# A change to a kernel

A Trainium2 kernel in Tile. Each change is traced through the code before it is run; then its result is given, and at the end why.

## The inputs

From the reference program:

~~~python
D_MODEL = 1024
BATCH = 1
SEQ = 256
DEPTH = 1
CHUNK = 64
Q_BLOCK = 128
EPS = 1e-6
MLA_HEADS = 8
MLA_NOPE = 64
MLA_ROPE = 32
MLA_QK = MLA_NOPE + MLA_ROPE
MLA_V = 64
MLA_Q_LORA = 384
MLA_KV_LORA = 256
ROPE_THETA = 10000.0
DIFF_HEADS = 4
DIFF_HEAD_DIM = 64
DIFF_V = 2 * DIFF_HEAD_DIM
REL_BUCKETS = 32
REL_MAX_DIST = 128
MIX_WIDTH = MLA_HEADS * MLA_V + DIFF_HEADS * DIFF_V
IN_WIDTHS = (MLA_Q_LORA, MLA_KV_LORA, MLA_ROPE,
             DIFF_HEADS * 2 * DIFF_HEAD_DIM, DIFF_HEADS * 2 * DIFF_HEAD_DIM, DIFF_HEADS * DIFF_V)
IN_WIDTH = sum(IN_WIDTHS)
IN_SPLITS = np.cumsum(IN_WIDTHS)[:-1].tolist()
N_GROUPS = 4
EXPERTS_PER_GROUP = 4
N_EXPERTS = N_GROUPS * EXPERTS_PER_GROUP
TOP_K = 2
D_EXPERT = 512
DEPTH_2 = 2
N_META = 16
CHUNK_2 = 128
PAD = CHUNK_2 - N_META
CONV_A_WIDTH = D_MODEL
CONV_A_K = 3
SSD_HEAD_DIM = 64
SSD_HEADS = D_MODEL // SSD_HEAD_DIM
SSD_INNER = SSD_HEADS * SSD_HEAD_DIM
SSD_GROUPS = 4
SSD_STATE = 128
SSD_CONV_K = 4
RET_HEADS = 4
def setup_inputs(seed=0):
    out = dict(first_inputs(seed))
    for name, value in second_inputs(seed + 1).items():
        if name != "x":
            out[name + "_2"] = value
    return out
def setup_inputs(seed=0):
    import zlib
    import numpy as np
    out = dict(_drawn_inputs(seed))
    spreads = {}
    factors = {'mla_cq_g': 8.0,
     'mla_ckv_g': 3.457,
     'mla_q_g': 7.144,
     'mla_k_g': 6.988,
     'diff_q_g': 4.896,
     'diff_k_g': 6.652,
     'b_rg': 22.204,
     'b_re': 45.457,
     'ssd_conv_b_2': 2.92,
     'ssd_norm_2': 31.898,
     'norm_ffn_post_2': 3.184,
     'diff_subln_g': 3.257,
     'norm_mix_post_2': 2.767}
    for name, (base, spread) in spreads.items():
        noise = np.random.default_rng([zlib.crc32(name.encode()), seed]).standard_normal(out[name].shape)
        drawn = base * np.exp(spread * noise) if base else spread * noise
        out[name] = __import__('jax').numpy.asarray(drawn.astype(out[name].dtype))
    for name, factor in factors.items():
        out[name] = (out[name] * factor).astype(out[name].dtype)
    return out
~~~

## The kernel

This version passes the check below. Parts that the changes do not touch are left out, as marked.

~~~python
import math
from contextlib import ExitStack
import numpy as np
import concourse.bass as bass
import concourse.bacc as bacc
import concourse.tile as tile
from concourse import mybir
from concourse._compat import with_exitstack
from concourse.bass_utils import run_bass_kernel_spmd as _run
F32 = mybir.dt.float32
F32R = mybir.dt.float32r
BF16 = mybir.dt.bfloat16
# ... lines 13 to 16 left out
P = 128
D = 1024
KD = D // P
SEQ = 256
META = 16
# ... lines 22 to 27 left out
def _chunks(w, per):
    k, f = w.shape
    kt, mt = k // P, f // P
    a = w.reshape(kt, P, mt // per, per, P).transpose(2, 1, 3, 0, 4)
    return np.ascontiguousarray(a).reshape(mt // per, P, per * kt * P)
def _rowsets(w, per):
    k, f = w.shape
    a = w.reshape(k // P // per, per, P, f).transpose(0, 2, 1, 3)
    return np.ascontiguousarray(a).reshape(k // P // per, P, per * f)
def _cols(v):
    return np.ascontiguousarray(v.reshape(-1, P).T)
# ... lines 39 to 42 left out
C1 = {}
C2 = {}
CC = {}
def _pack_cols(parts, index):
    at = 0
    out = []
    for name, a in parts:
        assert a.shape[0] == P and a.ndim == 2, name
        index[name] = (at, a.shape[1])
        at += a.shape[1]
        out.append(a)
    return np.ascontiguousarray(np.concatenate(out, axis=1))
def _rows(a, n=P):
    r = np.zeros((n, a.shape[1]), a.dtype)
    r[: a.shape[0]] = a
    return r
def _consts():
    p = np.arange(P)
    f32 = np.float32
    ident = np.eye(P, dtype=f32)
    tri = (p[:, None] <= p[None, :]).astype(f32)
    uinc = -(p[:, None] >= p[None, :]).astype(f32)
    blk64 = (p[:, None] // 64 == p[None, :] // 64).astype(f32)
    u32 = np.where((p[:, None] // 32 == p[None, :] // 32) & (p[:, None] >= p[None, :]), -1.0, 0.0).astype(f32)
    o96 = np.broadcast_to((p[:, None] < 96), (P, P)).astype(f32)
    o96b = np.broadcast_to(((p[:, None] + 64) % P < 96), (P, P)).astype(f32)
# ... lines 69 to 71 left out
    m_c = np.where((np.arange(16)[None, :] <= (p % 32)[:, None]) | ((p % 32)[:, None] >= META), NEG, 0.0).astype(f32)
    half = np.where((p[:, None] < 64) & (p[None, :] >= 64), NEG, 0.0).astype(f32)
    m_att = np.concatenate([half, zero, half], axis=1)
    inv = (np.float32(10000.0) ** (-np.arange(16, dtype=f32) / f32(16))).astype(f32)
    z64, h64 = np.zeros(64, f32), np.full(64, math.pi / 2, f32)
# ... lines 77 to 79 left out
    s32 = np.concatenate([-np.ones(16, f32), np.ones(16, f32)])
    k_sg = np.concatenate([np.ones(64, f32), s32, s32])
    trig = np.stack([k_inv, k_ph, k_sg], axis=1)
    ysum = (p[:, None] % 64 == p[None, :] % 64).astype(f32)
    lo = [0, 1, 2, 3, 4, 5, 6, 7, 8, 12, 16, 23, 32, 46, 64, 91]
    thr = [-1e9] + [float(-(lo[16 - j] - 1)) for j in range(1, 16)] + [float(lo[j - 15]) for j in range(16, 31)] + [1e9]
    val = [15 - j for j in range(16)] + [j + 1 for j in range(16, 31)]
    step = np.zeros((32, P), f32)
    for ki in range(4):
        for j in range(31):
            step[val[j], ki * 32 + j] += 1.0
            if j:
                step[val[j - 1], ki * 32 + j] -= 1.0
    thrc = np.tile(np.array(thr, f32), 4)[:, None]
    kblk = (p[:, None] // 32 == np.arange(4)[None, :]).astype(f32)
    first4 = np.broadcast_to(np.array([4.0, 3.0, 2.0, 1.0], f32)[None, :], (P, 4))
# ... lines 96 to 103 stand in the diff
    cosr, sinr = np.cos(ang).astype(f32), np.sin(ang).astype(f32)
    dec = []
    for h in range(4):
        lg = np.log(1.0 - 2.0 ** (-5.0 - h))
        c = np.arange(T2)
        full = np.where(c[None, :] >= p[:, None], np.exp(lg * np.maximum(c[None, :] - p[:, None], 0)), 0.0) / 16.0
        dec.append(full.astype(f32))
# ... lines 111 to 117 stand in the diff
    o["xT"] = np.ascontiguousarray(f["x"][0].T.reshape(KD, P, SEQ).transpose(1, 0, 2))
    o["cv"] = _cols(f["c"][0])
    o["metaT"] = np.ascontiguousarray(f["meta_2"].T.reshape(KD, P, META).transpose(1, 0, 2))
    pos = f["positions"][0].astype(np.int32) if f["positions"].dtype != np.int32 else f["positions"][0]
# ... lines 122 to 146 stand in the diff
    per = []
    for l in range(2):
        q = []
        for n, nm in (("nmp", "norm_mix_pre_2"), ("nmo", "norm_mix_post_2"), ("nfp", "norm_ffn_pre_2"),
                      ("nfo", "norm_ffn_post_2"), ("ssdn", "ssd_norm_2"), ("cb", "ssd_conv_b_2")):
            q.append((n, _cols(f[nm][l])))
        for t in range(3):
            q.append((f"ca{t}", _cols(f["conv_a_2"][l, t])))
        for t in range(4):
            q.append((f"cw{t}", _cols(f["ssd_conv_w_2"][l, t])))
        q.append(("dsk", np.ascontiguousarray(np.repeat(f["ssd_d_2"][l], 64).reshape(8, P).T)))
        q.append(("dtb", _rows(f["ssd_dt_bias_2"][l][:, None])))
        q.append(("alog", _rows(f["ssd_a_log_2"][l][:, None])))
        o7 = 3 * D + D + 2048
        q.append(("wdt", f["w_in_2"][l][:, o7:o7 + 16].reshape(KD, P, 16).transpose(1, 0, 2).reshape(P, KD * 16)))
        per.append(_pack_cols(q, C2))
    o["cl"] = np.ascontiguousarray(np.stack(per))
    o["w_ada"] = _chunks(f["w_ada"][0], 2)
    wi = f["w_in"][0]
    cq, ckv = wi[:, :384], wi[:, 384:640]
    kpe, dq, dk, dv = wi[:, 640:672], wi[:, 672:1184], wi[:, 1184:1696], wi[:, 1696:2208]
    def mix(*ws):
        return np.stack([a.reshape(D, -1, P) for a in ws], axis=2).reshape(D, -1)
    o["w_in"] = _chunks(np.concatenate([cq, ckv, kpe[:, KPE], mix(dq, dk)], axis=1), 2)
# ... lines 171 to 182 left out
    for l in range(2):
        w = f["w_in_2"][l]
        at = np.cumsum([0, D, D, D, D, 2 * D, 16, D, D, D, D, D, D, D, 4 * D])
        ab, ac, ax, z, xbc, _, rq, rk, rv, rg, sq, sk, sv, gt = [w[:, at[j]:at[j + 1]] for j in range(14)]
        o[f"sb{l}"] = _chunks(np.concatenate([sv, mix(sq, sk)], axis=1), 2)
        def heads(*ws):
            return np.concatenate([a.reshape(D, 4, -1) for a in ws], axis=2).reshape(D, -1)
        o[f"ret{l}"] = _chunks(np.concatenate([rv, heads(rq, rk, rg)], axis=1), 2)
        o[f"ssd{l}"] = _chunks(heads(xbc[:, :D], xbc[:, D:D + 512], xbc[:, D + 512:], z), 2)
        o[f"cv{l}"] = _chunks(mix(ac, ax, ab), 2)
        o[f"gu{l}"] = np.concatenate([
            _chunks(mix(gt[:, n * D:(n + 1) * D], f["w_branch_2"][l, n]), 2) for n in (1, 3, 0, 2)], axis=0)
# ... lines 195 to 198 left out
        for n, (a, b) in enumerate(((0, 8), (8, 16), (16, 22))):
            o[f"fo{l}_{n}"] = np.ascontiguousarray(fo[:, :, :, a:b]).reshape(4, P, 2 * (b - a) * P)
    return o
@with_exitstack
def kernel_body(ctx, tc, a, out, dbg=None):
    nc = tc.nc
    ET = mybir.EngineType
    PS = bass.MemoryType.PSUM
    const = ctx.enter_context(tc.tile_pool(name="const", bufs=1))
    wp = ctx.enter_context(tc.tile_pool(name="wp", bufs=3))
    sp = ctx.enter_context(tc.tile_pool(name="sp", bufs=3))
    hp = ctx.enter_context(tc.tile_pool(name="hp", bufs=1))
    mp = ctx.enter_context(tc.tile_pool(name="mp", bufs=1))
    act = nc.scalar.activation
    V = nc.vector
    def mm(o, l, r, start, stop):
        nc.tensor.matmul(o, l, r, start=start, stop=stop, skip_group_check=True)
    def stt(o, in0, s, in1, op0, op1):
        V.scalar_tensor_tensor(o, in0, s, in1, op0, op1)
    def show(name, ap):
        if dbg is not None and name in dbg:
            nc.sync.dma_start(dbg[name], ap)
    hm_ = {tag: hp.tile([P, KD, T2], F32, name=tag, tag=tag) for tag in ("h", "m")}
    def hold(tag):
        return hm_[tag]
    def raw_in(src, w=2048):
        raw = wp.tile([P, 2048], F32, name="raw", tag="raw")
        nc.sync.dma_start(raw[:, :w], src)
        return raw
    def split(s, n_el, pool=None):
        wh = (pool or sp).tile([P, 1024], F32R, name="wh", tag="wh")
        wl = (pool or sp).tile([P, 1024], F32R, name="wl", tag="wl")
        act(wh[:, :n_el], s, AF.Copy)
        V.tensor_sub(wl[:, :n_el], s, wh[:, :n_el].bitcast(F32))
        return wh, wl
    def wstream(src, kt, per, n, first=None):
        unit = max(1, 8 // kt)
        def units():
            for ci in range(n):
                raw = first if ci == 0 and first is not None else raw_in(src[ci], per * kt * P)
                for u in range(0, per, unit):
                    nu = min(unit, per - u)
                    n_el = nu * kt * P
                    yield nu, split(raw[:, u * kt * P:u * kt * P + n_el], n_el)
        def wk(w_, m):
            return lambda k: w_[:, (m * kt + k) * P:(m * kt + k + 1) * P]
        for nu, (wh, wl) in units():
            for m in range(nu):
                yield wk(wh, m), wk(wl, m)
    def acc_fm(ps, wh, wl, kt, xh, xl, k0=0, start=True, stop=True, cols=None):
        c = cols or slice(0, P)
        for k in range(kt):
            mm(ps, wh(k)[:, c], xh[k0 + k], start and k == 0, False)
            mm(ps, wh(k)[:, c], xl[k0 + k], False, False)
        for k in range(kt):
            mm(ps, wl(k)[:, c], xh[k0 + k], False, stop and k == kt - 1)
    def tok_rows(pss, src, per, xh, xl):
        kt = len(xh)
        for c in range(kt // per):
            raw = raw_in(src[c], per * 512)
            for u in range(per // 2):
                wh, wl = split(raw[:, u * 1024:(u + 1) * 1024], 1024)
                for i in range(2):
                    k, f = c * per + u * 2 + i, slice(i * 512, i * 512 + 512)
                    for j, ps in enumerate(pss):
                        t = slice(j * P, (j + 1) * P)
                        mm(ps, xh[k][:, t], wh[:, f], k == 0, False)
                        mm(ps, xh[k][:, t], wl[:, f], False, False)
                        mm(ps, xl[k][:, t], wh[:, f], False, k == kt - 1)
# ... lines 268 to 274 stand in the diff
    nc.gpsimd.memset(nones, -1.0)
# ... lines 276 to 282 stand in the diff
            lo = pool.tile([P, T2], F32R, name=tag, tag=tag)[:, :w]
            act(hi, src, AF.Copy)
            V.tensor_sub(lo, src, hi.bitcast(F32))
            return hi, lo
        return f
    def mk_rstd(scr):
        def f(ps, w, n, parts=P):
            r = scr(w, parts)
            act(r, ps, AF.Ln, scale=1.0 / n, bias=eps[:parts])
            act(r, r, AF.Exp, scale=-0.5)
            return r
        return f
    def sigm(scr, ps, w, eng=None):
        e = scr(w)
        act(e, ps, AF.Exp, scale=-1.0)
        (eng or V).tensor_scalar(e, e, 1e18, 1.0, ALU.min, ALU.add)
        act(e, e, AF.Ln)
        act(e, e, AF.Exp, scale=-1.0)
        return e
    mod = mp.tile([P, 48], F32, name="mod")
    cs = mp.tile([P, 8], F32, name="cs")
    cls = []
    for l in range(2):
        cl = mp.tile([P, a["cl"].shape[2]], F32, name=f"cl{l}")
        cls.append(cl)
    gate = mp.tile([P, 2, 16], F32, name="gate")
    sel = mp.tile([P, 2, 16], F32, name="sel")
    cnt = mp.tile([1, 1], I32, name="cnt")
    x1 = []
    moe = ExitStack()
    hm = moe.enter_context(tc.tile_pool(name="hm", bufs=1))
    def hbig(n):
        return hm.tile([P, 1024], F32R, name=f"hb{n}", tag=f"hb{n}")
    front = ExitStack()
    fp = front.enter_context(tc.tile_pool(name="fp", bufs=1))
    fs = front.enter_context(tc.tile_pool(name="fs", bufs=8))
    fw = front.enter_context(tc.tile_pool(name="fw", bufs=2))
    f2 = front.enter_context(tc.tile_pool(name="f2", bufs=4))
    ff = front.enter_context(tc.tile_pool(name="ff", bufs=6))
    fb = front.enter_context(tc.tile_pool(name="fb", bufs=4))
    fa = front.enter_context(tc.tile_pool(name="fa", bufs=2))
    pg = front.enter_context(tc.tile_pool(name="pg", bufs=2, space=PS))
    py = front.enter_context(tc.tile_pool(name="py", bufs=4, space=PS))
    pn = front.enter_context(tc.tile_pool(name="pn", bufs=1, space=PS))
    pb = front.enter_context(tc.tile_pool(name="pb", bufs=1, space=PS))
    def scr(w, parts=P):
        return fs.tile([P, 384], F32, name="s", tag="s")[:parts, :w]
    def fsc(w, parts=P):
        return ff.tile([P, SEQ], F32, name="f", tag="f")[:parts, :w]
    def keep(tag, w=SEQ, dt=F32):
        return fp.tile([P, w], dt, name=tag, tag=tag)
    def psg(w=512):
        return pg.tile([P, 512], F32, name="g", tag="g")[:, :w]
    def psy(w=512):
        return py.tile([P, 512], F32, name="y", tag="y")[:, :w]
    def psn(w=512):
        return pn.tile([P, 512], F32, name="n", tag="n")[:, :w]
    def psb(w=512):
        return pb.tile([P, 512], F32, name="b", tag="b")[:, :w]
    def khilo(tag, src, w=SEQ, big=None):
        t = keep(big or tag, 2 * w, F32R)
        hi, lo = t[:, :w], t[:, w:]
        act(hi, src, AF.Copy)
        V.tensor_sub(lo, src, hi.bitcast(F32))
        return hi, lo
    def sumsq(srcs, w, sc_, lhs=None):
        ps = psn(w)
        for n, s in enumerate(srcs):
            q = sc_(w)
            act(q, s, AF.Square)
            mm(ps, lhs if lhs is not None else ones, q, n == 0, n == len(srcs) - 1)
        return ps
# ... lines 355 to 416 stand in the diff
            yield from g
    def take(g, n):
        for _ in range(n):
# ... lines 420 to 521 stand in the diff
        pss = [psy(), psy()]
        yield from tok_rows(pss, a["w_dv"], 4, hh, hl)
        for j in range(2):
            act(dvt[j], pss[j], AF.Copy)
        for m in range(4):
            for lst, col, nm in ((dqs, "dqg", "dq"), (dks, "dkg", "dk")):
                ps = psg(SEQ)
                acc_fm(ps, *next(st), KD, hh, hl)
                r = rstd_f(sumsq([ps], SEQ, fsc, k1("blk64")), SEQ, 64)
                t = keep(f"{nm}{m}")
                stt(t, ps, k1(col), r, ALU.mult, ALU.mult)
                lst.append(t)
                yield
    dproj = diff_proj()
    cqs, ckvs = [], []
    for m in range(5):
        ps = psg(SEQ)
        acc_fm(ps, *next(st), KD, hh, hl)
        t = keep(f"cqkv{m}")
        act(t, ps, AF.Copy)
        take(biases, 2)
        (cqs if m < 3 else ckvs).append(t)
    def normed(tag, ts, n, cols):
        r = rstd_f(sumsq(ts, SEQ, fsc), SEQ, n)
        hs, ls = [], []
        for k, t in enumerate(ts):
            u = fsc(SEQ)
            stt(u, t, cols[:, k:k + 1], r, ALU.mult, ALU.mult)
# ... lines 550 to 553 left out
    ckh, ckl = normed("ckv", ckvs, 256, k1("ckv"))
    ps = psg(SEQ)
    acc_fm(ps, *next(st), KD, hh, hl)
    sqt = fsc(SEQ)
    act(sqt[:32], ps[:32], AF.Square)
    kps = psn(SEQ)
    mm(kps, ones[:32], sqt[:32], True, True)
    kss = keep("kss")
    act(kss, kps, AF.Copy)
    kp = fsc(SEQ)
    stt(kp, ps, k1("kpg"), csk, ALU.mult, ALU.mult)
    take(dproj, 1)
    take(biases, 2)
    yps = psn(SEQ)
    mm(yps, k1("ysum"), kp, True, True)
    ysb = keep("ysb")
    act(ysb, yps, AF.Copy)
    cqh, cql = normed("cq", cqs, 384, k1("cq"))
    def fs2():
        return f2.tile([P, 2, SEQ], F32, name="f2", tag="f2")
    st2 = wstream(a["w_uk"], 2, 4, 1)
    ks = []
    for m in range(4):
        ps = psg(SEQ)
        acc_fm(ps, *next(st2), 2, ckh, ckl)
        q = fsc(SEQ)
        act(q, ps, AF.Square)
        take(dproj, 1)
        sps = psn().rearrange("p (i t) -> p i t", i=2)
        for i in range(2):
            mm(sps[:, i], half2[:, i], q, i == 0, True)
        r = fs2()
        V.tensor_tensor(r, sps, kss.unsqueeze(1).broadcast_to([P, 2, SEQ]), ALU.add)
        act(r, r, AF.Ln, scale=1.0 / 96, bias=eps)
        act(r, r, AF.Exp, scale=-0.5)
# ... lines 589 to 597 left out
    for _ in tok_rows(pss, a["w_uv"], 2, ckh, ckl):
# ... lines 599 to 601 left out
    def softmax_rows(s, o, scale):
# ... lines 603 to 607 left out
        for n, c in enumerate(cut):
            act(o[:, c], s[:, c], AF.Exp, scale=scale, bias=mx[:, 2 + n:3 + n], accum_out=mx[:, 4 + n:5 + n])
        V.reciprocal(mx[:, 6:8], mx[:, 4:6])
        return [(c, mx[:, 6 + n:7 + n]) for n, c in enumerate(cut)]
    def pT_of(pm):
        ps = psy(384)
        for n in range(3):
            nc.tensor.transpose(ps[:, n * P:(n + 1) * P], pm[:, n * P:(n + 1) * P], ident)
        t = scr(384)
        act(t, ps, AF.Copy)
        return t
    cat_h, cat_l = [], []
    st2 = wstream(a["w_uq"], 3, 2, 4)
    qs = []
    def mla_q():
        ps = psg().rearrange("p (i t) -> p i t", i=2)
# ... lines 624 to 626 left out
        act(q, ps, AF.Square)
        sps = psn().rearrange("p (i t) -> p i t", i=2)
        for i in range(2):
            mm(sps[:, i], k1("o96b" if i else "o96"), q[:, i], i == 0, True)
        r = fs2()
        act(r, sps, AF.Ln, scale=1.0 / 96, bias=eps)
        act(r, r, AF.Exp, scale=-0.5)
        t = keep(f"qp{len(qs) // 2}", 2 * SEQ)
        tv = t.rearrange("p (i t) -> p i t", i=2)
        for i in range(2):
            stt(tv[:, i], ps[:, i], k1("qg")[:, i:i + 1], r[:, i], ALU.mult, ALU.mult)
        V.tensor_tensor(t, t, csq, ALU.mult)
        qs.extend([tv[:, 0], tv[:, 1]])
    def mla_a(h):
        s = psy(384)
        mm(s, identb, m_att, True, False)
# ... lines 643 to 649 left out
    for h in range(8):
# ... lines 651 to 655 left out
        if h % 2:
            take(dproj, 1)
        else:
            take(adas, 1)
        take(dproj if h < 3 else adas, 1 if h < 7 else 0)
        for c, rd in rds:
            V.tensor_scalar(pm[:, c], pm[:, c], rd, None, ALU.mult)
        t = pT_of(pm)
        if h % 2 == 0:
            ops = psy(SEQ)
        o = ops[64 * (h % 2):64 * (h % 2) + 64]
        mm(o[:, 0:128], mvt[0][:, h * 64:h * 64 + 64], t[:, 0:128], True, True)
        mm(o[:, 128:256], mvt[0][:, h * 64:h * 64 + 64], t[:, 128:256], True, False)
        mm(o[:, 128:256], mvt[1][:, h * 64:h * 64 + 64], t[:, 256:384], False, True)
        if h % 2:
            f = scr(SEQ)
            act(f, ops, AF.Copy)
# ... lines 673 to 680 stand in the diff
    lps = psn(2)
    mm(lps, ones[:64], lq, True, True)
    le = mp.tile([P, 2], F32, name="le")
    act(le, lps, AF.Exp)
    nlam = mp.tile([P, 1], F32, name="nlam")
    stt(nlam, le[:, 1:2], -(0.8 - 0.6), le[:, 0:1], ALU.add, ALU.subtract)
    def diff_a(h):
        pms = []
        for m in range(2):
            r_ = slice(64 * m, 64 * m + 64)
            s = psy(384)
            mm(s[:, 0:128], dqs[h][r_, 0:128], dks[h][r_, 0:128], True, True)
            mm(s[:, 128:384], dqs[h][r_, 128:256], dks[h][r_], True, True)
            u = scr(384)
            stt(u, s, 0.125, bias[:, :, h], ALU.mult, ALU.add)
# ... lines 696 to 699 left out
    for h in range(4):
        (p0, r0), (p1_, r1) = nxt
        if h + 1 < 4:
            nxt = diff_a(h + 1)
        take(adas, 1)
        for n in range(2):
            c, rd = r1[n]
            V.tensor_scalar(p1_[:, c], p1_[:, c], rd, nlam, ALU.mult, ALU.mult)
            stt(p0[:, c], p0[:, c], r0[n][1], p1_[:, c], ALU.mult, ALU.add)
        t = pT_of(p0)
        o = psy(SEQ)
        vs = slice(h * P, h * P + P)
# ... lines 712 to 714 left out
        r = rstd_s(sumsq([o], SEQ, scr), SEQ, P)
        f = scr(SEQ)
        stt(f, o, k1("subln"), r, ALU.mult, ALU.mult)
        act(f, f, AF.Copy, scale=0.8)
        hi, lo = khilo(f"od{h}", f, big=f"qp{h}")
        cat_h.append(hi)
        cat_l.append(lo)
    stt(colA[:, 8:], sc2, 1.0, k1("norm2"), ALU.add, ALU.mult)
    st = wstream(a["w_o"], KD, 2, 4)
    nps = psn(SEQ)
    xm = hold("m")
    for m in range(KD):
        ps = psg(SEQ)
        acc_fm(ps, *next(st), KD, cat_h, cat_l)
        t = xm[:, m, :SEQ]
        stt(t, ps, g1[:, m:m + 1], x[m], ALU.mult, ALU.add)
        q = scr(SEQ)
        act(q, t, AF.Square)
        mm(nps, ones, q, m == 0, m == KD - 1)
        x1.append(t)
        show(f"x1_{m}", t)
    rs = rstd_s(nps, SEQ, D)
    ht = [[hbig(2 * q + i).rearrange("p (j c) -> p j c", j=2) for i in range(2)] for q in range(2)]
    lg = psg(40).rearrange("p (j c) -> p j c", j=2)
    pre = [raw_in(a["w_moe"][0, c]) for c in range(3)]
    reg = ExitStack()
    reg.enter_context(tc.manual_schedule(engines={ET.PE, ET.DVE, ET.Activation}))
    take(adas, 1)
# ... lines 743 to 745 left out
        act(u, t, AF.Identity, bias=sh2[:, k:k + 1])
# ... lines 747 to 781 left out
    for _ in cg:
# ... lines 783 to 821 left out
    def experts(s0, pre, early):
# ... lines 823 to 826 left out
        wr_ = mo.enter_context(tc.tile_pool(name=q + "w", bufs=1 if s0 else 5))
# ... lines 828 to 836 left out
        def chunk(e, c):
            if s0:
                raw = wr_.tile([P, 2048], F32, name="raw", tag="raw")
# ... lines 840 to 877 left out
        def gemm(ps, e, c0, nch, lhs, side=None):
            n = nch * 4
            for c in range(nch):
                raw = chunk(e, c0 + c)
# ... lines 882 to 891 left out
        def gate_up(e, st, side=None):
# ... lines 893 to 975 left out
    with tc.issue_after(routed.ins):
        yb, mo = experts(0, pre, ready)
    hs = [hold("h")[:, k] for k in range(KD)]
    nc.scalar.dma_start(hold("h")[:, :, :META], a["metaT"])
    rs0 = mp.tile([P, T2], F32, name="rs0")
    def add_moe(s0, base, yb, mo):
        with ExitStack() as ex:
            qp = ex.enter_context(tc.tile_pool(name=f"q{s0}", bufs=4))
            for k in range(KD):
                t = hs[k][:, META:]
                stt(t, yb[k // 2][:, k % 2], g2[:, k:k + 1], base[k], ALU.mult, ALU.add)
            ps = mo.bank()[:, :T2]
            for k in range(KD):
                q = qp.tile([P, T2], F32, name="q", tag="q")
                act(q, hs[k], AF.Square)
                mm(ps, ones, q, k == 0, k == KD - 1)
            act(rs0, ps, AF.Ln, scale=1.0 / D, bias=eps)
            act(rs0, rs0, AF.Exp, scale=-0.5)
        mo.close()
    add_moe(0, x1, yb, mo)
    with tc.If(over > P):
        add_moe(P, [t[:, META:] for t in hs], *experts(P, None, {}))
# ... lines 998 to 1004 stand in the diff
    bs = ctx.enter_context(tc.tile_pool(name="bs", bufs=8))
    bf = ctx.enter_context(tc.tile_pool(name="bf", bufs=6))
    vp = ctx.enter_context(tc.tile_pool(name="vp", bufs=1))
    vt = vp.tile([P, 2, 1024], F32, name="vt")
    nc.sync.dma_start(vt.rearrange("p a b -> p (a b)"), a["ssd0"][0])
    xp = ctx.enter_context(tc.tile_pool(name="xp", bufs=2))
    c2p = ctx.enter_context(tc.tile_pool(name="c2p", bufs=1))
    pg2 = ctx.enter_context(tc.tile_pool(name="pg2", bufs=3, space=PS))
    py2 = ctx.enter_context(tc.tile_pool(name="py2", bufs=4, space=PS))
    pn2 = ctx.enter_context(tc.tile_pool(name="pn2", bufs=1, space=PS))
    def gen(w=T2):
        return ga.tile([P, T2], F32, name="a", tag="a")[:, :w]
    def scr(w, parts=P):
        return bs.tile([P, T2 + NB_], F32, name="s", tag="s")[:parts, :w]
    def fsc(w, parts=P):
        return bf.tile([P, T2], F32, name="f", tag="f")[:parts, :w]
    def psg(w=512):
        return pg2.tile([P, 512], F32, name="g", tag="g")[:, :w]
    def psy(w=512):
        return py2.tile([P, 512], F32, name="y", tag="y")[:, :w]
    def psn(w=512):
        return pn2.tile([P, 512], F32, name="n", tag="n")[:, :w]
    hilo_n = mk_hilo(gn, "n")
# ... lines 1028 to 1030 left out
    rstd_f = mk_rstd(fsc)
    def sumsq(srcs, w, sc_):
        ps = psn(w)
        for n, s in enumerate(srcs):
            q = sc_(w)
            act(q, s, AF.Square)
            mm(ps, ones, q, n == 0, n == len(srcs) - 1)
        return ps
    def sumsq2(srcs, w):
        qs_ = [scr(w) for _ in srcs]
        for q, s in zip(qs_, srcs):
            act(q, s, AF.Square)
        nc.gpsimd.tensor_tensor(qs_[0], qs_[0], qs_[1], ALU.add)
        ps = psn(w)
        mm(ps, ones, qs_[0], True, True)
        return ps
    c2 = c2p.tile([P, a["c2"].shape[1]], F32, name="c2")
    cut2 = CC["cos"][0]
    nc.scalar.dma_start(c2[:, :cut2], a["c2"][:, :cut2])
    def k2(n):
        s, w = CC[n]
        return c2[:, s:s + w]
    masks = {}
    for n in ("m_st", "m_ca", "m_c"):
        wd = a[n].shape[1]
# ... lines 1056 to 1059 left out
    KA, KB, KC = slice(0, P), slice(P, 2 * P), slice(2 * P, T2)
    NB = T2 - P
    selc = c2p.tile([48, 16], F32R, name="selc")
    def layer(l, hs, rs=None):
        first = l == 0
        q0 = 0 if first else META
        TQ = T2 - q0
        tq = slice(q0, T2)
        oB, oC, W2 = P - q0, 2 * P - q0, TQ + NB
        cl = cls[l]
# ... lines 1070 to 1072 left out
        if rs is None:
            rs = rstd_s(sumsq(hs, T2, scr), T2, D)
        xh, xl, xt = [], [], {}
        with tc.manual_schedule(engines={ET.DVE}):
# ... lines 1077 to 1087 left out
        def proj(st, w=T2, q=False):
# ... lines 1089 to 1091 left out
        def softplus(z, w, parts=P):
# ... lines 1093 to 1103 left out
        def gated(n):
            last = n == 2
# ... lines 1106 to 1122 left out
        wdh = mp.tile([P, KD * 16], F32R, name="wdh", tag="wdh")
# ... lines 1124 to 1126 left out
        ea = mp.tile([16, 1], F32, name="ea", tag="ea")
# ... lines 1128 to 1131 left out
        acs = mp.tile([48, T2], F32R, name="acs", tag="acs")
# ... lines 1133 to 1215 left out
        def ssd_mix(g):
# ... lines 1217 to 1274 left out
            rs = rstd_s(sumsq2(outs, TQ), TQ, 256)
# ... lines 1276 to 1388 left out
        for _ in sb_proj(0):
# ... lines 1390 to 1393 left out
        rv = [vt[:, j] for j in range(2)]
# ... lines 1395 to 1405 left out
        def rope(w, sl, q):
            p1 = proj(st2, w, q)
            yield
            p2 = proj(st2, w, q)
# ... lines 1410 to 1430 left out
        def ret_mix(r):
# ... lines 1432 to 1454 left out
            rs = rstd_s(sumsq2(yp, TQ), TQ, 256)
# ... lines 1456 to 1463 left out
        for _ in v_rows(st2, evac2):
            pass
        for _ in ret_proj(0):
# ... lines 1467 to 1470 left out
        st = wstream(a[f"cv{l}"], KD, 2, 12)
        ys[0] = []
        for m in range(KD):
            pc = proj(st)
            cc = fsc(T2)
# ... lines 1476 to 1479 left out
            cv = fsc(T2)
# ... lines 1481 to 1491 left out
        def post(srcs, gain, hq, tag, each=None):
# ... lines 1493 to 1506 left out
            rs = rstd_s(ps, TQ, D)
            with tc.manual_schedule(engines={ET.DVE}):
                us, late = {}, {}
# ... lines 1510 to 1521 left out
        st = wstream(a[f"wo{l}"], KD, 2, 4)
# ... lines 1523 to 1544 left out
        st = wstream(a[f"fi{l}"], KD, 2, KFF)
# ... lines 1546 to 1594 left out
~~~

## The check

Each version is built for the chip and then run in the instruction-level simulator with its race detector on. The run must end, and the outputs must be finite and agree with the reference within bounds. A version can fail by a data race, a semaphore race, a deadlock, NaN or inf, wrong values, a read of memory that it has not written, or a refusal by the build. The simulator fills memory that was never written with NaN and refuses most reads of bytes that still belong to an earlier tile. Tile gives a tile its slot at its first write; tiles of one tag take their slots in the order in which the code first writes them, while other ready work may be reordered; a deadlock over slots is found when the kernel is built.

## Change 1, to the kernel above

~~~diff
--- before.py
+++ after.py
@@ -96,8 +96,8 @@
     stri = (p[:, None] < p[None, :]).astype(f32)
     iota = np.ascontiguousarray(np.broadcast_to(np.arange(256, dtype=f32)[None, :], (P, 256)))
     cm = [("ident", ident), ("iota", iota), ("m_st", strict), ("m_ca", causal), ("m_c", m_c)]
-    c1 = [("blk64", blk64), ("o96", o96), ("o96b", o96b), ("ysum", ysum), ("stri", stri), ("m_att", m_att), ("trig", trig),
-          ("step", _rows(step)), ("thr", thrc), ("kblk", kblk), ("first4", first4)]
+    c1a = [("trig", trig), ("step", _rows(step)), ("thr", thrc), ("kblk", kblk)]
+    c1b = [("blk64", blk64), ("o96", o96), ("o96b", o96b), ("ysum", ysum), ("stri", stri), ("m_att", m_att), ("first4", first4)]
     pos = (112 + np.arange(T2)).astype(f32)
     finv = (np.float32(10000.0) ** (-np.arange(128, dtype=f32) / f32(128))).astype(f32)
     ang = (pos[None, :] * finv[:, None]).astype(f32)
@@ -111,7 +111,7 @@
     m16 = _rows(np.where(np.arange(16)[None, :] < np.arange(16)[:, None], NEG, 0.0).astype(f32))
     selc = (((p[:, None] < 16) | ((p[:, None] >= 32) & (p[:, None] < 48))) & (p[:, None] % 32 == np.arange(16)[None, :])).astype(f32)
     c2 = [("selc", selc), ("tri", tri), ("uinc", uinc), ("u32", u32), ("m16", m16), ("cos", cosr), ("sin", sinr), ("dec", np.concatenate(dec, axis=1))]
-    return c1, c2, cm
+    return c1a, c1b, c2, cm
 def pack(i):
     f = {n: np.asarray(a) for n, a in i.items()}
     o = {}
@@ -122,25 +122,26 @@
     posq = np.broadcast_to(pos[None, :], (P, SEQ))
     posk = np.repeat(pos.reshape(64, 4).T, 32, axis=0)
     o["pos"] = np.ascontiguousarray(np.concatenate([posq, posk], axis=1))
-    c1, c2, cm = _consts()
+    c1a, c1b, c2, cm = _consts()
     kg = f["mla_k_g"][0]
     lam = np.zeros((P, 4), np.float32)
     for n, nm in enumerate(("lambda_q1", "lambda_k1", "lambda_q2", "lambda_k2")):
         lam[:64, n] = f[nm][0]
     bias20 = np.concatenate([f["b_rg"][0], f["b_re"][0]])
-    parts = c1 + [
-        ("b_ada", _cols(f["b_ada"][0])),
-        ("norm1", _cols(f["norm1_g"][0])), ("norm2", _cols(f["norm2_g"][0])),
+    parta = c1a + [("b_ada", _cols(f["b_ada"][0])), ("norm1", _cols(f["norm1_g"][0])), ("relb", _rows(f["rel_bias"]))]
+    parts = c1b + [
+        ("norm2", _cols(f["norm2_g"][0])),
         ("cq", _cols(f["mla_cq_g"][0])), ("ckv", _cols(f["mla_ckv_g"][0])),
         ("qg", np.stack([f["mla_q_g"][0][QROWS], f["mla_q_g"][0][QROWS2]], axis=1)),
         ("kg", np.tile(kg[:64], 2)[:, None]), ("kpg", kg[64:][KPE][:, None]),
         ("dqg", np.tile(f["diff_q_g"][0], 2)[:, None]), ("dkg", np.tile(f["diff_k_g"][0], 2)[:, None]),
         ("subln", f["diff_subln_g"][0][:, None]), ("lam", lam),
-        ("relb", _rows(f["rel_bias"])),
         ("bias20", np.broadcast_to(bias20[None, :], (P, 20))),
         ("wr", np.concatenate([f["w_rg"][0], f["w_re"][0]], axis=1).reshape(KD, P, 20).transpose(1, 0, 2).reshape(P, KD * 20)),
     ]
-    o["c1"] = _pack_cols(parts, C1)
+    for n, part in enumerate((parta, parts)):
+        o["c1" + "ab"[n]] = _pack_cols(part, C1)
+        C1.update({nm: (n,) + C1[nm] for nm, _ in part})
     o["c2"] = _pack_cols(c2, CC)
     for n, v in cm:
         o[n] = v
@@ -268,7 +269,6 @@
                 yield
     nc.scalar.preload_act_table_set("natural_log_exp_and_others")
     ident = const.tile([P, P], F32, name="ident")
-    nc.sync.dma_start(ident, a["ident"])
     ones = const.tile([P, P], F32, name="ones")
     nc.gpsimd.memset(ones, 1.0)
     nones = const.tile([P, P], F32, name="nones")
@@ -276,7 +276,6 @@
     eps = const.tile([P, 1], F32, name="eps")
     nc.gpsimd.memset(eps, EPS)
     identb = const.tile([P, P], BF16, name="identb")
-    V.tensor_copy(identb, ident)
     def mk_hilo(pool, tag):
         def f(src, w):
             hi = pool.tile([P, T2], F32R, name=tag, tag=tag)[:, :w]
@@ -355,62 +354,68 @@
     rstd_f = mk_rstd(fsc)
     rstd_s = mk_rstd(scr)
     ct, cv = mp.tile([P, 8], F32, name="ct"), mp.tile([P, 8], F32, name="cv")
-    nc.scalar.dma_start(cv, a["cv"])
-    act(ct, cv, AF.Exp, scale=-1.0)
-    V.tensor_scalar(ct, ct, 1e18, 1.0, ALU.min, ALU.add)
-    V.reciprocal(ct, ct)
-    V.tensor_tensor(cs, cv, ct, ALU.mult)
     half2 = fp.tile([P, 2, P], F32, name="half2")
-    nc.gpsimd.memset(half2, 0.0)
+    onez = fp.tile([P, 15], F32, name="onez")
+    csz = fp.tile([P, KD, 15], F32, name="csz")
+    for t in (onez, csz, half2):
+        nc.gpsimd.memset(t, 0.0)
+    nc.gpsimd.memset(onez[:, 7:8], 1.0)
     for i in range(2):
         nc.gpsimd.memset(half2[64 * i:64 * i + 64, i], 1.0)
-    onez = fp.tile([P, 15], F32, name="onez")
-    nc.gpsimd.memset(onez, 0.0)
-    nc.gpsimd.memset(onez[:, 7:8], 1.0)
-    csz = fp.tile([P, KD, 15], F32, name="csz")
-    nc.gpsimd.memset(csz, 0.0)
-    V.tensor_copy(csz[:, :, 7], cs)
-    def ada(group, eng):
-        ps = psb(P)
-        held = []
-        for n, (ci, e) in enumerate(eng):
-            if e is not None and group < 2:
-                raw = raw_in(a["w_ada"][group * 4 + ci])
-            else:
-                raw = fw.tile([P, 2048], F32, name="araw", tag="araw")
-                nc.sync.dma_start(raw, a["w_ada"][group * 4 + ci])
-            rv = raw.rearrange("p (m k c) -> p m k c", m=2, k=KD)
-            if e is not None:
-                accu = fa.tile([P, 2, P], F32, name="accu", tag="accu")
-                if e is V:
-                    V.tensor_scalar(accu, rv[:, :, 0], cs[:, 0:1], None, ALU.mult)
-                    for k in range(1, KD):
-                        stt(accu, rv[:, :, k], cs[:, k:k + 1], accu, ALU.mult, ALU.add)
-                else:
-                    for m in range(2):
-                        e.tensor_tensor(rv[:, m], rv[:, m], cs.unsqueeze(2).to_broadcast([P, KD, P]), ALU.mult)
-                    e.tensor_tensor(rv[:, :, 0:4], rv[:, :, 0:4], rv[:, :, 4:8], ALU.add)
-                    e.tensor_tensor(rv[:, :, 0:2], rv[:, :, 0:2], rv[:, :, 2:4], ALU.add)
-                    e.tensor_tensor(accu, rv[:, :, 0], rv[:, :, 1], ALU.add)
-                held.append((ci, accu))
-            else:
-                for m in range(2):
-                    c = ci * 2 + m
-                    for k in range(KD):
-                        first = not any(q is None for _, q in eng[:n])
-                        mm(ps[:8], csz[:, k, 7 - c:15 - c], rv[:, m, k], first and m == 0 and k == 0, False)
-            if n < 3:
-                yield
-        for n, (ci, accu) in enumerate(held):
-            for m in range(2):
-                c = ci * 2 + m
-                mm(ps[:8], onez[:, 7 - c:15 - c], accu[:, m], False, n == len(held) - 1 and m == 1)
+    G_ = nc.gpsimd
+    def ada_load(group, ci, pool=None):
+        if pool is wp:
+            raw = raw_in(a["w_ada"][group * 4 + ci])
+        else:
+            raw = fw.tile([P, 2048], F32, name="araw", tag="araw")
+            nc.sync.dma_start(raw, a["w_ada"][group * 4 + ci])
+        return raw.rearrange("p (m k c) -> p m k c", m=2, k=KD)
+    def ada_pe(ps, rv, ci, m, first):
+        c = ci * 2 + m
+        for k in range(KD):
+            mm(ps[:8], csz[:, k, 7 - c:15 - c], rv[:, m, k], first and k == 0, False)
+    def ada_v(rv, ms=slice(0, 2)):
+        accu = fa.tile([P, 2, P], F32, name="accu", tag="accu")
+        V.tensor_scalar(accu[:, ms], rv[:, ms, 0], cs[:, 0:1], None, ALU.mult)
+        for k in range(1, KD):
+            stt(accu[:, ms], rv[:, ms, k], cs[:, k:k + 1], accu[:, ms], ALU.mult, ALU.add)
+        return accu
+    def ada_g(rv):
+        accu = fa.tile([P, 2, P], F32, name="accu", tag="accu")
+        for m in range(2):
+            G_.tensor_tensor(rv[:, m], rv[:, m], cs.unsqueeze(2).to_broadcast([P, KD, P]), ALU.mult)
+        for n in (4, 2):
+            G_.tensor_tensor(rv[:, :, 0:n], rv[:, :, 0:n], rv[:, :, n:2 * n], ALU.add)
+        G_.tensor_tensor(accu, rv[:, :, 0], rv[:, :, 1], ALU.add)
+        return accu
+    def ada_fold(ps, accu, ci, m, last):
+        c = ci * 2 + m
+        mm(ps[:8], onez[:, 7 - c:15 - c], accu[:, m], False, last)
+    def ada_end(ps, group):
         rows = fp.tile([8, P], F32, name="rows", tag="rows")
         V.tensor_copy(rows, ps[:8])
         cp = psb(8)
         nc.tensor.transpose(cp, rows, ident[:8, :8])
         s = slice(group * 8, group * 8 + 8)
         V.tensor_tensor(mod[:, s], cp, k1("b_ada")[:, s], ALU.add)
+    def ada(group, eng):
+        ps = psb(P)
+        held = []
+        first = True
+        for n, (ci, e) in enumerate(eng):
+            rv = ada_load(group, ci)
+            if e is None:
+                for m in range(2):
+                    ada_pe(ps, rv, ci, m, first and m == 0)
+                first = False
+            else:
+                held.append((ci, ada_v(rv) if e is V else ada_g(rv)))
+            if n < 3:
+                yield
+        for n, (ci, accu) in enumerate(held):
+            for m in range(2):
+                ada_fold(ps, accu, ci, m, n == len(held) - 1 and m == 1)
+        ada_end(ps, group)
         yield
     def chain(*gs):
         for g in gs:
@@ -420,102 +425,188 @@
             next(g, None)
     def mcol(group):
         return mod[:, group * 8:group * 8 + 8]
-    c1 = fp.tile([P, a["c1"].shape[1]], F32, name="c1")
+    c1 = [fp.tile([P, a[n].shape[1]], F32, name=n) for n in ("c1a", "c1b")]
     def k1(n):
-        s, w = C1[n]
-        return c1[:, s:s + w]
-    G_ = nc.gpsimd
+        i, s, w = C1[n]
+        return c1[i][:, s:s + w]
     late = ((0, G_), (1, None), (2, V), (3, None))
-    adas = chain(ada(0, ((0, None), (1, V), (2, None), (3, V))), ada(1, ((0, None), (1, V), (2, None), (3, V))), *[ada(n, late) for n in range(2, 5)], ada(5, tuple((n, None) for n in range(4))))
+    adas = chain(*[ada(n, late) for n in range(2, 5)], ada(5, tuple((n, None) for n in range(4))))
+    sh1, sc1, g1, sh2, sc2, g2 = [mcol(n) for n in range(6)]
+    thr = fp.tile([P, 64], F32, name="thr")
+    bias = fp.tile([P, 384, 4], F32, name="bias")
+    dpart = [mp.tile([P, 16], BF16, name=f"dp{n}") for n in range(3)]
+    posf = fp.tile([P, 320], F32, name="posf")
+    bpss = []
+    def bias_add():
+        done = len(bpss) - (1 if at[1] % 32 else 0)
+        for n, bps in bpss[:done]:
+            o = slice(n * 128, n * 128 + 128)
+            V.tensor_tensor(bias[:, o], bps, k1("m_att")[:, o].unsqueeze(2).broadcast_to([P, 128, 4]), ALU.add)
+        del bpss[:done]
+    tiles = ((0, 0), (1, 0), (1, 1))
+    at = [0, 0]
+    sms = []
+    def bias_sm(n):
+        for _ in range(n):
+            qt, kt = tiles[at[0] // 32]
+            gk = kt * 32 + at[0] % 32
+            sm = fb.tile([P, P], BF16, name="sm", tag="sm", bufs=13)
+            V.tensor_scalar(sm, posf[:, qt * P:(qt + 1) * P], thr[:, gk:gk + 1], None, ALU.is_le)
+            sms.append(sm)
+            at[0] += 1
+    def bias_mm(n):
+        for _ in range(n):
+            qt, kt = tiles[at[1] // 32]
+            g = at[1] % 32
+            if g == 0:
+                bpss.append((qt + kt, psy().rearrange("p (k h) -> p k h", h=4)))
+            bo = bpss[-1][1][:, g * 4:g * 4 + 4].rearrange("p k h -> p (k h)")
+            sm = sms.pop(0)
+            for n_, d in enumerate(dpart):
+                mm(bo, sm, d, n_ == 0 and g == 0, n_ == 2)
+            at[1] += 1
+    def bias_gen():
+        while at[1] < 96:
+            bias_sm(4 - len(sms))
+            bias_mm(4)
+            if at[1] % 32 == 0:
+                bias_add()
+            yield
+    biases = bias_gen()
+    reg = ExitStack()
+    reg.enter_context(tc.manual_schedule(engines={ET.PE, ET.DVE, ET.Activation, ET.Pool, ET.SP}))
+    nc.sync.dma_start(cv, a["cv"])
+    act(ct, cv, AF.Exp, scale=-1.0)
+    V.tensor_scalar(ct, ct, 1e18, 1.0, ALU.min, ALU.add)
+    V.reciprocal(ct, ct)
+    V.tensor_tensor(cs, cv, ct, ALU.mult)
+    V.tensor_copy(csz[:, :, 7], cs)
+    r1 = [ada_load(1, 0)]
+    nc.sync.dma_start(c1[0], a["c1a"])
     posi = fp.tile([P, 320], I32, name="posi")
-    nc.scalar.dma_start(posi, a["pos"])
-    nc.scalar.dma_start(c1, a["c1"])
-    posf = fp.tile([P, 320], F32, name="posf")
-    V.tensor_copy(posf, posi)
-    take(adas, 3)
+    nc.sync.dma_start(posi, a["pos"])
+    nc.sync.dma_start(ident, a["ident"])
+    r1 += [ada_load(1, 1, wp), ada_load(1, 2), ada_load(1, 3, wp)]
     xall = hold("h")
     nc.sync.dma_start(xall[:, :, META:], a["xT"])
     x = [xall[:, k, META:] for k in range(KD)]
-    take(adas, 5)
-    iota = const.tile([P, SEQ], F32, name="iota")
-    nc.scalar.dma_start(iota, a["iota"])
-    for l in range(2):
-        nc.scalar.dma_start(cls[l], a["cl"][l])
-    m_att = fp.tile([P, 384], BF16, name="m_att")
-    nc.gpsimd.tensor_copy(m_att, k1("m_att"))
-    sh1, sc1, g1, sh2, sc2, g2 = [mcol(n) for n in range(6)]
+    r0 = [ada_load(0, 0, wp), ada_load(0, 1), ada_load(0, 2), ada_load(0, 3, wp)]
+    raw0 = raw_in(a["w_in"][0])
+    nc.sync.dma_start(c1[1], a["c1b"])
+    ps1 = psb(P)
+    ada_pe(ps1, r1[0], 0, 0, True)
+    dps = psy(4)
+    mm(dps, k1("step")[:32], k1("relb")[:32], True, True)
+    ada_pe(ps1, r1[0], 0, 1, False)
+    g_ac = ada_g(r1[1])
+    V.tensor_copy(posf, posi)
+    V.tensor_copy(identb, ident)
+    V.tensor_scalar(thr, posf[:, SEQ:], k1("thr"), None, ALU.subtract)
+    tr = k1("trig")
+    ang, kf = keep("ang"), keep("kf")
+    csk, csq = keep("csk"), keep("csq", 2 * SEQ)
+    big = 12582912.0
+    p1 = 6.28125
+    p2 = float(np.array(int(np.float32(2 * math.pi - p1).view(np.int32)) & -4096, np.int32).view(np.float32))
+    p3 = 2 * math.pi - p1 - p2
+    def angles():
+        yield V.tensor_scalar(ang, posf[:, :SEQ], tr[:, 0:1], None, ALU.mult)
+        yield V.tensor_scalar(kf, ang, 1.0 / (2 * math.pi), big, ALU.mult, ALU.add)
+        yield V.tensor_scalar(kf, kf, -big, None, ALU.add)
+        for c in (p1, p2, p3):
+            yield stt(ang, kf, -c, ang, ALU.mult, ALU.add)
+        yield V.tensor_scalar(ang, ang, tr[:, 1:2], None, ALU.add)
+        yield V.tensor_scalar(kf, ang, math.pi, -2 * math.pi, ALU.is_gt, ALU.mult)
+        yield V.tensor_tensor(ang, ang, kf, ALU.add)
+        yield V.tensor_scalar(ang, ang, 3.1415925, -3.1415925, ALU.min, ALU.max)
+    def parts():
+        delta = mp.tile([P, 4], F32, name="delta")
+        yield V.tensor_copy(delta, dps)
+        dblk = mp.tile([P, 4, 4], F32, name="dblk")
+        yield V.tensor_tensor(dblk, k1("kblk").unsqueeze(2).broadcast_to([P, 4, 4]), delta.unsqueeze(1).broadcast_to([P, 4, 4]), ALU.mult)
+        dres = dblk.rearrange("p k h -> p (k h)")
+        yield V.tensor_copy(dpart[0], dres)
+        for n in range(2):
+            r = mp.tile([P, 16], F32, name=f"dr{n}")
+            yield V.tensor_tensor(r, dres, dpart[n], ALU.subtract)
+            yield V.tensor_copy(dpart[n + 1], r)
+            dres = r
+    angs, prt = angles(), parts()
+    for n in range(10):
+        take(angs, 1)
+        if n > 3:
+            take(prt, 2)
+        else:
+            bias_sm(1)
+    bias_mm(4)
+    act(csk, ang, AF.Sin)
+    nc.scalar.preload_act_table_set("natural_log_exp_and_others")
+    for ci in (2, 3):
+        for m in range(2):
+            ada_pe(ps1, r1[ci], ci, m, False)
+            bias_sm(8)
+            bias_mm(8)
+    V.tensor_scalar(csk, csk, tr[:, 2:3], None, ALU.mult)
+    G_.memset(csq[0:64, :SEQ], 1.0)
+    G_.memset(csq[64:128, SEQ:], 1.0)
+    for b0, cc in ((64, slice(0, SEQ)), (0, slice(SEQ, 2 * SEQ))):
+        act(csq[b0:b0 + 32, cc], csk[0:32], AF.Copy)
+        act(csq[b0 + 32:b0 + 64, cc], csk[64:96], AF.Copy)
+    for m in range(2):
+        ada_fold(ps1, g_ac, 1, m, m == 1)
+    ada_end(ps1, 1)
     colA = mp.tile([P, 16], F32, name="colA")
     stt(colA[:, :8], sc1, 1.0, k1("norm1"), ALU.add, ALU.mult)
-    rs = rstd_f(sumsq(x, SEQ, fsc), SEQ, D)
+    xn = hold("m")[:, :, :SEQ]
+    for k in range(KD):
+        act(xn[:, k], x[k], AF.Square)
+    for n in (4, 2, 1):
+        G_.tensor_tensor(xn[:, 0:n], xn[:, 0:n], xn[:, n:2 * n], ALU.add)
+    bias_sm(8)
+    ps0 = psb(P)
+    ada_pe(ps0, r0[0], 0, 0, True)
+    nx = psn(SEQ)
+    mm(nx, ones, xn[:, 0], True, True)
+    rs = rstd_f(nx, SEQ, D)
+    bias_mm(8)
+    ada_pe(ps0, r0[0], 0, 1, False)
+    G_.tensor_tensor(xn[:, 5:8], xall[:, 5:8, META:], rs.unsqueeze(1).broadcast_to([P, 3, SEQ]), ALU.mult)
+    for k in range(5, KD):
+        G_.tensor_scalar(xn[:, k], xn[:, k], colA[:, k:k + 1], None, ALU.mult)
+    for k in range(5):
+        stt(xn[:, k], x[k], colA[:, k:k + 1], rs, ALU.mult, ALU.mult)
+    v_ac = ada_v(r0[1])
+    for m in range(2):
+        ada_pe(ps0, r0[2], 2, m, False)
+    ada_pe(ps0, r0[3], 3, 0, False)
+    for m in range(2):
+        ada_fold(ps0, v_ac, 1, m, False)
+    v_ac = ada_v(r0[3], slice(1, 2))
+    ada_fold(ps0, v_ac, 3, 1, True)
+    ada_end(ps0, 0)
+    wp0 = [[sp.tile([P, 1024], F32R, name=f"w{c}", tag=f"w{c}") for c in "hl"] for _ in range(2)]
+    def wh0(m):
+        act(wp0[m][0], raw0[:, m * 1024:m * 1024 + 1024], AF.Copy)
+    def wl0(m):
+        V.tensor_sub(wp0[m][1], raw0[:, m * 1024:m * 1024 + 1024], wp0[m][0].bitcast(F32))
+    wh0(0)
     hb = [hbig(n) for n in range(4)]
     hh = [hb[k // 4][:, k % 4 * SEQ:(k % 4 + 1) * SEQ] for k in range(KD)]
     hl = [hb[2 + k // 4][:, k % 4 * SEQ:(k % 4 + 1) * SEQ] for k in range(KD)]
     for k in range(KD):
-        t, u = fsc(SEQ), fsc(SEQ)
-        stt(t, x[k], colA[:, k:k + 1], rs, ALU.mult, ALU.mult)
-        act(u, t, AF.Identity, bias=sh1[:, k:k + 1])
-        act(hh[k], u, AF.Copy)
-        V.tensor_sub(hl[k], u, hh[k].bitcast(F32))
-    tr = k1("trig")
-    ang, kf = keep("ang"), keep("kf")
-    csk, csq = keep("csk"), keep("csq", 2 * SEQ)
-    V.tensor_scalar(ang, posf[:, :SEQ], tr[:, 0:1], None, ALU.mult)
-    big = 12582912.0
-    V.tensor_scalar(kf, ang, 1.0 / (2 * math.pi), big, ALU.mult, ALU.add)
-    V.tensor_scalar(kf, kf, -big, None, ALU.add)
-    p1 = 6.28125
-    p2 = float(np.array(int(np.float32(2 * math.pi - p1).view(np.int32)) & -4096, np.int32).view(np.float32))
-    p3 = 2 * math.pi - p1 - p2
-    for c in (p1, p2, p3):
-        stt(ang, kf, -c, ang, ALU.mult, ALU.add)
-    V.tensor_scalar(ang, ang, tr[:, 1:2], None, ALU.add)
-    V.tensor_scalar(kf, ang, math.pi, -2 * math.pi, ALU.is_gt, ALU.mult)
-    V.tensor_tensor(ang, ang, kf, ALU.add)
-    V.tensor_scalar(ang, ang, 3.1415925, -3.1415925, ALU.min, ALU.max)
-    sin = act(csk, ang, AF.Sin)
-    with tc.issue_after(sin.ins):
-        nc.scalar.preload_act_table_set("natural_log_exp_and_others")
-    V.tensor_scalar(csk, csk, tr[:, 2:3], None, ALU.mult)
-    nc.gpsimd.memset(csq[0:64, :SEQ], 1.0)
-    nc.gpsimd.memset(csq[64:128, SEQ:], 1.0)
-    for r0, cc in ((64, slice(0, SEQ)), (0, slice(SEQ, 2 * SEQ))):
-        act(csq[r0:r0 + 32, cc], csk[0:32], AF.Copy)
-        act(csq[r0 + 32:r0 + 64, cc], csk[64:96], AF.Copy)
-    dps = psb(4)
-    mm(dps, k1("step")[:32], k1("relb")[:32], True, True)
-    delta = mp.tile([P, 4], F32, name="delta")
-    V.tensor_copy(delta, dps)
-    dblk = mp.tile([P, 4, 4], F32, name="dblk")
-    V.tensor_tensor(dblk, k1("kblk").unsqueeze(2).broadcast_to([P, 4, 4]), delta.unsqueeze(1).broadcast_to([P, 4, 4]), ALU.mult)
-    dpart, dres = [], dblk.rearrange("p k h -> p (k h)")
-    for n in range(3):
-        d = mp.tile([P, 16], BF16, name=f"dp{n}")
-        V.tensor_copy(d, dres)
-        if n < 2:
-            r = mp.tile([P, 16], F32, name=f"dr{n}")
-            V.tensor_tensor(r, dres, d, ALU.subtract)
-            dres = r
-        dpart.append(d)
-    thr = fp.tile([P, 64], F32, name="thr")
-    V.tensor_scalar(thr, posf[:, SEQ:], k1("thr"), None, ALU.subtract)
-    bias = fp.tile([P, 384, 4], F32, name="bias")
-    def bias_gen():
-        for qt, n in ((0, 0), (1, 0), (1, 1)):
-            bps = psb().rearrange("p (k h) -> p k h", h=4)
-            for g in range(32):
-                gk = n * 32 + g
-                sm = fb.tile([P, P], BF16, name="sm", tag="sm", bufs=8)
-                V.tensor_scalar(sm, posf[:, qt * P:(qt + 1) * P], thr[:, gk:gk + 1], None, ALU.is_le)
-                bo = bps[:, g * 4:g * 4 + 4].rearrange("p k h -> p (k h)")
-                for n_, d in enumerate(dpart):
-                    mm(bo, sm, d, n_ == 0 and g == 0, n_ == 2)
-                if g % 4 == 3 and g < 31:
-                    yield
-            o = slice((qt + n) * 128, (qt + n) * 128 + 128)
-            V.tensor_tensor(bias[:, o], bps, k1("m_att")[:, o].unsqueeze(2).broadcast_to([P, 128, 4]), ALU.add)
-            yield
-    biases = bias_gen()
-    st = wstream(a["w_in"], KD, 2, 7)
+        act(hh[k], xn[:, k], AF.Identity, bias=sh1[:, k:k + 1])
+        lo_i = stt(hl[k], xn[:, k], sh1[:, k:k + 1], hh[k].bitcast(F32), ALU.add, ALU.subtract)
+        if k == 3:
+            wl0(0)
+    wh0(1)
+    wl0(1)
+    reg.close()
+    m_att = fp.tile([P, 384], BF16, name="m_att")
+    nc.gpsimd.tensor_copy(m_att, k1("m_att"))
+    bias_add()
+    def one(w_):
+        return lambda k: w_[:, k * P:(k + 1) * P]
+    st = chain(((one(h_), one(l_)) for h_, l_ in wp0), wstream(a["w_in"][1:], KD, 2, 6))
     dvt = [keep(f"dv{j}", 512) for j in range(2)]
     dqs, dks = [], []
     def diff_proj():
@@ -673,8 +764,13 @@
             hi, lo = khilo("om", f, big=("ckv0", "ckv1", "cq0", "cq1")[h // 2])
             cat_h.append(hi)
             cat_l.append(lo)
+    iota = const.tile([P, SEQ], F32, name="iota")
+    nc.scalar.dma_start(iota, a["iota"])
+    for l in range(2):
+        nc.scalar.dma_start(cls[l], a["cl"][l])
     take(dproj, 12)
     take(biases, 24)
+    bias_add()
     lq = mp.tile([64, 2], F32, name="lq")
     lm = k1("lam")[:64].rearrange("p (m n) -> p m n", n=2)
     V.tensor_tensor(lq, lm[:, :, 0], lm[:, :, 1], ALU.mult)
@@ -998,7 +1094,7 @@
     moe.close()
     for k in range(KD):
         show(f"b1_{k}", hs[k])
-    gn = ctx.enter_context(tc.tile_pool(name="gn", bufs=16))
+    gn = ctx.enter_context(tc.tile_pool(name="gn", bufs=13))
     ga = ctx.enter_context(tc.tile_pool(name="ga", bufs=24))
     gy = ctx.enter_context(tc.tile_pool(name="gy", bufs=32))
     NB_ = T2 - P
~~~

### Trace

1. Hunks in order.
   - `_consts`/`pack`: constant pack `c1` becomes `c1a` and `c1b`, and `C1` entries become `(n, at, width)`.
   - `ident` load and `identb` copy move down.
   - `ada` is split into helpers, and groups 0 and 1 leave the `adas` chain.
   - A manual-schedule prologue on PE, DVE, Activation, Pool and SP now covers loads, `ps1`/`ps0` (tag `b`, 1 bank), bias banks (tag `y`, 4 banks), `sm` (8 to 13 slots), tags `raw` (3), `araw` (2), `accu` (2), `wh`/`wl` (3), and `xn` in `hold("m")`.
   - `iota` and `cls` loads move after the MLA heads.
   - Pool `gn` (tag `n`) goes from 16 to 13 slots.

2. Does every `k1` name resolve, and is it loaded before its read? `C1.update({nm: (n,) + C1[nm] ...})` matches `i, s, w = C1[n]`. The prologue reads `step`, `relb`, `thr`, `trig`, `kblk`, `norm1` and `b_ada`, all in part a, loaded by `nc.sync.dma_start(c1[0], a["c1a"])`. `m_att` is in part b and is first read after `reg.close()`. `ident` is loaded before `V.tensor_copy(identb, ident)` and before any transpose.

3. Can the ordered SP queue stall for ever on `raw` or `araw`? `araw` is written by r1[0], r1[2], r0[1], r0[2]; the third write needs the two `ada_pe` calls on r1[0], which need `csz` and that load. The fourth needs r1[2], consumed on PE after the early `bias_mm`. `raw` is written by r1[1], r1[3], r0[0], r0[3], raw0; the fourth needs `ada_g(r1[1])` on Pool, the fifth `ada_pe` on r1[3]. Each release depends only on data loaded earlier in SP order. `c1b` comes after them, and none of those releases reads it. The queue moves.

4. Does single bank `b` cycle properly? First writes run `ps1`, `cp`, `ps0`, `cp`. `V.tensor_copy(rows, ps[:8])` frees the accumulator before the transpose, and the `mod` add frees `cp`. The first `ada_pe` has start at m = 0, k = 0 alone, over `ps[:8]` and 128 columns; all later matmuls add to the same region. Rows for group 0 are c = 0,1 (PE), 2,3 (fold), 4,5 (PE), 6 (PE), 7 (fold of `slice(1, 2)`, where only `accu[:, 1]` is written and read). All eight are covered. The third `accu` reuses the slot of `g_ac`, whose folds come earlier.

5. Do the bias counters agree? The ten-turn loop runs the ten yields of `angles`, takes four `sm`, and gives `parts` twelve turns for seven yields, so `dpart` is complete before `bias_mm(4)`. Four rounds of eight bring `at` to 36, and the later eight to 44. Up to 12 matmul groups sit in bank 2. `bias_add` after the region has `len(bpss)` = 2 and 44 % 32 = 12, so only the finished tile is added. `bias_gen` then needs 52/4 = 13 turns; it adds at 64 and at 96. Ten turns come in the `cqkv` loop, two later, and the rest at `take(biases, 24)` at the latest. One held `y` bank beside the two of `dv` leaves a bank spare. `sm` never has more than 8 outstanding against 13 slots.

6. Are the new values the same as the old? `xn` squares are folded 4, 2, 1 on Pool into `xn[:, 0]`, and `mm(nx, ones, xn[:, 0], True, True)` sums partitions. Pool then rewrites 5 to 7 and DVE 0 to 4; the order against the square's readers is Tile's tracking. `hl` = (xn + sh1) − hh equals the old difference. No Pool operand is PSUM, since `rs`, `colA` and `xall` are SBUF. The Trainium skill, on its PSUM page, bars GpSimd from PSUM only.

7. Does the first weight chunk match? `wp0` holds two 1024-column halves of `w_in[0]`, in `wh`/`wl` with three slots. `one` indexes k·P as `wk` does with m = 0. Then `wstream(a["w_in"][1:], KD, 2, 6)` yields 12 more, 14 in all: 5 + 1 + 8, as consumed.

8. Do the remaining `adas` turns fit? A group still gives four turns (three under `n < 3`, one at the end); the removed `take(adas, 3)` and `take(adas, 5)` were the eight turns of groups 0 and 1. This is consistent.

9. `iota` and `cls` are still loaded before the routing and the layers; no printed line reads them earlier.

10. What does `gn` with 13 slots have to hold? `hilo_n = mk_hilo(gn, "n")`, and each call takes two tiles of tag `n`: `hi = pool.tile([P, T2], F32R, name=tag, tag=tag)` and the same for `lo`. `layer` opens `xh, xl, xt = [], [], {}`; the lines that fill these (1077 to 1087) are left out. What is printed is that a layer has KD = 8 feature blocks, and `gn` formerly had 16 = 2·8 slots, exactly one hi and one lo each.

11. Run it by hand on that reading. Calls k = 0 to 5 take slots 1 to 12, and the hi of k = 6 takes 13. The lo of k = 6 needs a slot freed. A slot frees only after the last use of its tile, here a read. The readers are projections: `acc_fm` walks k = 0..7 over `xh` and `xl`, and every later `proj` (the `cv` stream, `ret`, `sb`, gates) reads `xh[0]` and `xl[0]` again. So `xh[0]` stays alive until the last projection of the layer.

12. Could a projection proceed with 13 tiles? Its k = 6 step needs `xl[6]`, which has no slot, and later projections read `xl[6]` too, so they cannot finish first. The 14th tile waits for the last projection, and that waits for the 14th tile. Could the cut be excused by fewer tiles? That would need lo tiles in another pool, yet `mk_hilo` draws both from one `pool`. The cycle closes.

13. Weighing: the prologue traces clean in slots, banks, values and names. The 16-to-13 cut of `gn` leaves three of a layer's sixteen operand tiles without a place, on every schedule, and slot deadlocks are found at build, ahead of any simulated fault. The remaining doubt is the unseen fill of `xh`/`xl`. The forecast is a deadlock over tag `n`.

Verdict before the run: it deadlocks (chance of passing: 7 in 100).

### Result

The version deadlocked.

~~~text
DeadlockException: Deadlock detected!
Tile acs_19531 (needed by I-19577, InstMemset from kernel.py::1238) is waiting for a slot of tag 'acs' (without tag= or offset=, a tile's tag is its name) of pool 'mp' (bufs=1); all of that tag's slots are held by acs_9891.
Tile raw_10319 (needed by I-10320, InstDMACopy from kernel.py::227) is waiting for a slot of tag 'raw' (without tag= or offset=, a tile's tag is its name) of pool 'wp' (bufs=3); all of that tag's slots are held by raw_10024, raw_10131, raw_10206.
Tile wdh_19522 (needed by I-19524, InstActivation from kernel.py::1221) is waiting for a slot of tag 'wdh' (without tag= or offset=, a tile's tag is its name) of pool 'mp' (bufs=1); all of that tag's slots are held by wdh_9882.
Tile ea_19526 (needed by I-19527, InstActivation from kernel.py::1224) is waiting for a slot of tag 'ea' (without tag= or offset=, a tile's tag is its name) of pool 'mp' (bufs=1); all of that tag's slots are held by ea_9886.
Tile wh_10083 (needed by I-10085, InstActivation from kernel.py::232) is waiting for a slot of tag 'wh' (without tag= or offset=, a tile's tag is its name) of pool 'sp' (bufs=3); all of that tag's slots are held by wh_10026, wh_9895, wh_9973.
Tile g_10023 (needed by I-10030, InstMatmult from kernel.py::216) is waiting for a slot of tag 'g' (without tag= or offset=, a tile's tag is its name) of pool 'pg2' (bufs=3); all of that tag's slots are held by g_9894, g_9937, g_9972.
Tile n_9875 (needed by I-9876, InstTensorTensor from kernel.py::1181) is waiting for a slot of tag 'n' (without tag= or offset=, a tile's tag is its name) of pool 'gn' (bufs=13); all of that tag's slots are held by n_9835, n_9839, n_9843, n_9845, n_9849, n_9851, n_9855, n_9857, n_9861, n_9863, n_9867, n_9869, n_9873.
If the tiles on a line above must be live at the same time, raise bufs= for their tag or give some of them another tag.
  line 1687, in kernel: nc = build(arrays)
  line 1680, in build: with tile.TileContext(nc) as tc:
~~~

## Trying a fix

Steps 10 to 12 found this fault. `n_9875` waits on tag 'n' of pool 'gn' (bufs=13), whose thirteen holders are listed; its writer I-9876, InstTensorTensor, fits a `mk_hilo` lo, likely step 11's fourteenth tile. The remaining lines likely queue behind it. Sixteen slots are needed.

~~~diff
--- before.py
+++ after.py
@@ -1095,5 +1095,5 @@
     for k in range(KD):
         show(f"b1_{k}", hs[k])
-    gn = ctx.enter_context(tc.tile_pool(name="gn", bufs=13))
+    gn = ctx.enter_context(tc.tile_pool(name="gn", bufs=16))
     ga = ctx.enter_context(tc.tile_pool(name="ga", bufs=24))
     gy = ctx.enter_context(tc.tile_pool(name="gy", bufs=32))
~~~

Sixteen slots hold the hi and lo of all KD = 8 blocks, so the projections can run and release them. The three restored slots cost 3 * T2 * 4 bytes per partition. The printed pools of the layer phase are otherwise as in the passing version, and the enlarged `sm` belongs to the front, so space should suffice. The remaining risk is a race or wrong value in the reordered prologue, which the failed build never let the simulator reach. Chance of passing: 88 in 100.

The patched version passed the check.

The build and the check pass with `bufs=16`, so the patch cures the deadlock and the prologue's values and order hold in the simulator; the patched version was not run on a chip. It gives up the saving of three slots and keeps the rest. "fits a `mk_hilo` lo" is false: the message places I-9876 at "kernel.py::1181", and `mk_hilo` stands near line 284. The step 11 match and the queueing guessed at left-out lines.

## Why change 1 failed

The deciding rule is the one the build applies: tiles of one tag that are live at the same time need as many slots of that tag, and a slot is freed by its tile's last use. Before the change, `bufs=16` on `gn` gave each hi and lo of the KD = 8 feature blocks its own slot, by the trace's count, so the fill of `xh`/`xl` did not have to wait for a projection of its own layer.

On a chip. The build stops while the instructions are being ordered, so no program exists and nothing reaches a chip.

The trace in hindsight. The forecast was right, and by the real cause. Step 11 decided it. One support in steps 10 and 12 fails: they take the tiles to come from `mk_hilo`, but the message places the waiting InstTensorTensor at line 1181, which by the hunk header `-998,7 +1094,7` is old line 1085, among the left-out fill lines 1077 to 1087. The writer of that tile therefore stands in the fill itself, and that `mk_hilo` draws both from one `pool` proves nothing about it; the count of 16 does not depend on this. Steps 10 to 12 rested on left-out lines for the fill and for most of its readers; the message bears out the shortage at thirteen tiles, and the patched version shows that 16 slots are enough. It passed with the prologue unchanged, so the clean verdicts of steps 2 to 9 are borne out as far as the check reaches; no run tested a prologue step alone.

To carry over. When a change lowers `bufs` of a pool, count the tiles of each tag that must be live together: here one hi and one lo for each of 8 feature blocks, all kept until the last projection on the trace's reading, so by that count anything below 16 deadlocks.
